# A change to a kernel

A Trainium2 kernel in Tile. Each change is traced through the code before it is run; then its result is given, and at the end why.

## The inputs

From the reference program:

~~~python
D_MODEL = 1024
BATCH = 1
SEQ = 128
DEPTH = 2
DEC_BATCH = 1
DEC_SEQ = 128
PAST_LEN = 128
GRID_W = 64
N_ATTN = 4
DH_ATTN = 64
W_ATTN = N_ATTN * 2 * DH_ATTN
N_FOUR = 4
DG_FOUR = 128
W_FOUR = N_FOUR * DG_FOUR
N_MLSTM = 4
DH_MLSTM = 128
W_MLSTM = N_MLSTM * DH_MLSTM
N_GATE = 4 * N_MLSTM
P_IN = 3 * W_ATTN + W_FOUR + 4 * W_MLSTM + N_GATE
SPLIT_AT = (W_ATTN, 2 * W_ATTN, 3 * W_ATTN, 3 * W_ATTN + W_FOUR,
            3 * W_ATTN + W_FOUR + W_MLSTM, 3 * W_ATTN + W_FOUR + 2 * W_MLSTM,
            3 * W_ATTN + W_FOUR + 3 * W_MLSTM, 3 * W_ATTN + W_FOUR + 4 * W_MLSTM)
N_BRANCH = 3
D_FF = 2816
N_MOD = 9
CHUNK = 64
Q_BLOCK = 128
ROPE_BASE = 10000.0
ROPE_AXIS_PAIRS = DH_ATTN // 4
ATTN_SCALE = DH_ATTN ** -0.5
MLSTM_K_SCALE = DH_MLSTM ** -0.5
EPS = 1e-6
kernel_name = 'hybrid_diffattn_fnet_mlstm_macaron_step'
~~~

The reference program's inputs, by name, type and shape:

~~~text
x_prompt: float32 [1, 128, 1024]
x_sample: float32 [1, 128, 1024]
cache_k: float32 [1, 2, 4, 128, 128]
cache_v: float32 [1, 2, 4, 128, 128]
state_C: float32 [1, 2, 2, 4, 128, 128]
state_n: float32 [1, 2, 2, 4, 128]
state_m: float32 [1, 2, 2, 4]
c: float32 [1, 1024]
c_ctx: float32 [1024]
w_ada: float32 [2, 1024, 9216]
b_ada: float32 [2, 9216]
g_norm: float32 [2, 3, 1024]
w_ffn1_in: float32 [2, 1024, 5632]
w_ffn1_out: float32 [2, 2816, 1024]
w_ffn2_in: float32 [2, 1024, 5632]
w_ffn2_out: float32 [2, 2816, 1024]
w_in: float32 [2, 1024, 4112]
b_mgate: float32 [2, 16]
attn_lambda: float32 [2, 4, 64]
g_attn_sub: float32 [2, 128]
g_mlstm: float32 [2, 128]
w_branch_gate: float32 [2, 1024, 3072]
w_br_attn: float32 [2, 512, 1024]
w_br_four: float32 [2, 512, 1024]
w_br_mlstm: float32 [2, 512, 1024]
w_out: float32 [2, 1024, 1024]
g_final: float32 [1024]
~~~

## The kernel

This version passes the check below. Parts that the changes do not touch are left out, as marked.

~~~python
from contextlib import ExitStack
import math
import numpy as np
import concourse.bass as bass
import concourse.tile as tile
from concourse import mybir
from concourse._compat import with_exitstack
F32 = mybir.dt.float32
F32R = mybir.dt.float32r
BF16 = mybir.dt.bfloat16
AF = mybir.ActivationFunctionType
ALU = mybir.AluOpType
AX = mybir.AxisListType
P = 128
D = 1024
KD = D // P
T = 128
DEPTH = 2
H = 4
DFF = 2816
NF = DFF // P
N_MOD = 9
EPS = 1e-6
GRID_W = 64
ROPE_BASE = 10000.0
NEG = -1e30
MK_SCALE = 128.0 ** -0.5
ATT_SCALE = 64.0 ** -0.5
N_RAW = 6
N_SPLIT = 6
N_BLK = 17
N_T2 = 8
BRANCHES = (1, 0, 2)
VERBOSE = False
# ... lines 35 to 80 left out
    def __init__(self, src, k, f):
        self.src, self.k, self.f = src, k, f
        self.shape = [P, k, f]
        self.tile = None
        self.left = 0
class Unit:
    def __init__(self, chunk, k0, k1, f0, f1, split=True):
        self.chunk, self.k0, self.k1, self.f0, self.f1 = chunk, k0, k1, f0, f1
        self.split = split
        self.hi = self.lo = None
        chunk.left += 1
    def raw(self):
        return self.chunk.tile[:, self.k0:self.k1, self.f0:self.f1]
class Step:
    def __init__(self, fn, units=(), pump=True, lanes=False, ahead=()):
        self.fn, self.units, self.pump, self.lanes = fn, list(units), pump, lanes
        self.ahead = list(ahead)
@with_exitstack
def trunk_kernel(ctx: ExitStack, tc: tile.TileContext, a: dict):
    nc = tc.nc
    PSUM = bass.MemoryType.PSUM
    const = ctx.enter_context(tc.tile_pool(name="const", bufs=1))
    rawp = ctx.enter_context(tc.tile_pool(name="raw", bufs=N_RAW))
    wp = ctx.enter_context(tc.tile_pool(name="wsplit", bufs=N_SPLIT))
    blkp = ctx.enter_context(tc.tile_pool(name="blk", bufs=N_BLK))
    tp = ctx.enter_context(tc.tile_pool(name="tmp", bufs=2))
    psp = ctx.enter_context(tc.tile_pool(name="ps", bufs=1, space=PSUM))
    ctx.enter_context(tc.manual_schedule())
    ve, ac, pe, po = nc.vector, nc.scalar, nc.tensor, nc.gpsimd
    def blk(shape, name, dt=F32):
        return blkp.tile(shape, dt, tag="blk", name=name)
    def tmp(shape, name, dt=F32, bufs=2):
        return tp.tile(shape, dt, tag=name, name=name, bufs=bufs)
    def t2(shape, name, dt=F32):
        return tp.tile(shape, dt, tag="t2", name=name, bufs=N_T2)
    def pm(shape):
        return psp.tile(shape, F32, tag="m", name="pm", bufs=3)
    def pd(shape):
        return psp.tile(shape, F32, tag="d", name="pd", bufs=1)
    def pa(shape):
        return psp.tile(shape, F32, tag="a", name="pa", bufs=2)
    def pb(shape):
        return psp.tile(shape, F32, tag="b", name="pb", bufs=2)
    cst = const.tile([P, C_MF], F32, name="cst")
# ... lines 125 to 127 left out
    bm = cst[0:36, C_BM:C_BM + 4]
    def mm(out, lhsT, rhs, start=True, stop=True):
        pe.matmul(out, lhsT, rhs, start=start, stop=stop)
    def mm3(out, sh, sl, mh, ml, start, stop):
        pe.matmul(out, sh, mh, start=start, stop=False)
        pe.matmul(out, sh, ml, start=False, stop=False)
        pe.matmul(out, sl, mh, start=False, stop=stop)
    def trans(out, in_, n=128):
        pe.transpose(out, in_, ident[:n, :n])
    def flat(t):
        return t.rearrange("p a b -> p (a b)")
    def hilo(src, hi, lo):
        ac.copy(hi, src)
        ve.tensor_sub(lo, src, hi.bitcast(F32))
    G = [slice(0, T), slice(T, 2 * T)]
    par = blk([P, 256], "par")
    xnat = [blk([P, D], f"xnat{g}") for g in range(2)]
    gb = const.tile([36, 3 * DEPTH], F32, name="gb")
    nc.sync.dma_start(out=par, in_=a["par"])
    nc.sync.dma_start(out=cst[:, 0:C_CS], in_=a["cst"][:, 0:C_CS])
    ac.dma_start(out=xnat[0], in_=a["x_prompt"][0])
    ac.dma_start(out=xnat[1], in_=a["x_sample"][0])
    ones = const.tile([P, P], F32, name="ones")
    po.memset(ones, 1.0)
    expo = const.tile([P, 8], F32, name="expo")
    po.memset(expo, -0.5)
    cTp = const.tile([P, KD, 32], F32, name="cTp")
    po.memset(cTp, 0.0)
    po.dma_start(out=gb, in_=a["gb"])
    xT = const.tile([P, KD, 2 * T], F32, name="xT")
    parT = [const.tile([P, 124], F32, name="parT0"), const.tile([P, 112], F32, name="parT1")]
    mods = {}
    for l in range(DEPTH):
        for m in range(N_MOD):
            mods[l, m] = const.tile([P, KD, 2], F32, name=f"mod{l}_{m}")
    gfin = parT[0][:, 96:104]
    gsub = const.tile([P, DEPTH], F32, name="gsub")
    lamn = const.tile([P, DEPTH], F32, name="lamn")
    identb = const.tile([P, P], BF16, name="identb")
    maskb = const.tile([P, 2, P], BF16, name="maskb")
# ... lines 168 to 170 left out
    late = []
    def add(fn, units=(), pump=True, ln=False, ahead=()):
        steps.append(Step(fn, units, pump, ln, ahead))
    def pump_lanes(which=(0, 1, 2)):
        moved = False
        for ln in [lanes[i] for i in which]:
            while ln:
                try:
                    next(ln[0])
                    moved = True
                    break
                except StopIteration:
                    ln.pop(0)
        return moved
    def mid():
        if run["lanes"]:
            pump_lanes((0,))
    def s_params():
        t0 = pa([P, 124])
        trans(t0, par[0:124, 0:128], 124)
        ac.activation(cTp[:, :, 0:2].rearrange("p k g -> p g k"),
                      t0[:, 108:124].rearrange("p (g k) -> p g k", g=2), AF.Silu)
        ve.tensor_copy(parT[0], t0)
        t1 = pa([P, 112])
        trans(t1, par[0:112, 128:256], 112)
        ve.tensor_copy(parT[1], t1)
    late_in = {}
    def s_loads():
        late_in["msk"] = t2([P, 2, P], "msk")
        late_in["lamp"] = t2([P, DEPTH, 4, 64], "lamp")
        po.dma_start(out=late_in["lamp"], in_=a["attn_lambda"].partition_broadcast(P))
        po.dma_start(out=cst[:, C_CS:C_MF], in_=a["cst"][:, C_CS:C_MF])
        po.dma_start(out=late_in["msk"], in_=a["cst"][:, C_MF:C_END].rearrange("p (d t) -> p d t", d=2))
    def s_params2():
        msk, lamp = late_in["msk"], late_in["lamp"]
        for l in range(DEPTH):
            lam_init = 0.8 - 0.6 * math.exp(-0.3 * l)
            ve.tensor_scalar(gsub[:, l:l + 1], parT[0][:, 104 + l:105 + l], 1.0 - lam_init, None,
                             op0=ALU.mult)
        ve.tensor_copy(identb, ident)
        ve.tensor_copy(maskb, msk)
        lpp = t2([P, DEPTH, 2, 64], "lpp")
        ve.tensor_mul(lpp, lamp[:, :, 0:4:2, :], lamp[:, :, 1:4:2, :])
        ls = tmp([P, DEPTH, 2], "ls", bufs=1)
        ve.reduce_sum(ls, lpp, axis=AX.X)
        le = tmp([P, DEPTH, 2], "le", bufs=1)
        ac.activation(le, ls, AF.Exp)
        ve.tensor_sub(lamn, le[:, :, 1], le[:, :, 0])
# ... lines 219 to 221 left out
    def x_in():
        for g in range(2):
            for k4 in range(2):
                t = pm([P, 4, P])
                for i in range(4):
                    trans(t[:, i, :], xnat[g][:, (4 * k4 + i) * P:(4 * k4 + i + 1) * P])
                (ve.tensor_copy if k4 else ac.copy)(xT[:, 4 * k4:4 * k4 + 4, G[g]], t)
    def mod_steps(l, m):
        st = {}
        out = []
        for j in range(4):
            ch = Chunk(a["w_ada"][l, j * 256:(j + 1) * 256, m * D:(m + 1) * D], 2, D)
            u = Unit(ch, 0, 2, 0, D, split=False)
            def fn(u=u, j=j):
                if j == 0:
                    st["ps"] = pd([P, 256])
                raw = u.raw()
                for e in range(2):
                    k = 2 * j + e
                    for q in range(4):
                        mm(st["ps"][32 * q:32 * q + 32, :], cTp[:, k, :],
                           raw[:, e, 256 * q:256 * q + 256], start=(k == 0), stop=(k == KD - 1))
                if j == 3:
                    st["ev"] = tmp([P, 256], "adaev", bufs=1)
                    ac.copy(st["ev"], st["ps"])
            out.append((fn, [u]))
        def post():
            sp_ = pd([P, 2, 8])
            for c in range(2):
                mm(sp_[:, c, :], st["ev"][:, c * P:(c + 1) * P], sel8)
            o = mods[l, m].rearrange("p (q c) g -> p c q g", c=2)
            bT = parT[l][:, m * KD:(m + 1) * KD].unsqueeze(2).to_broadcast([P, KD, 2])
            n = m // 3
            ve.tensor_copy(o, sp_.rearrange("p c (q g) -> p c q g", g=2))
            o = mods[l, m]
            ve.tensor_add(o, o, bT)
            if m % 3 == 1:
                gT = parT[l][:, 72 + n * KD:72 + (n + 1) * KD].unsqueeze(2).to_broadcast([P, KD, 2])
                ve.scalar_tensor_tensor(o, o, 1.0, gT, op0=ALU.add, op1=ALU.mult)
            elif m % 3 == 2 and m != 5:
                ve.tensor_scalar(o, o, 0.5, None, op0=ALU.mult)
        out.append((post, []))
        return out
    class Norm:
        def __init__(self, scale, shift):
            self.scale, self.shift = scale, shift
            self.y = self.sum = self.last = None
        def begin(self, early=True):
            if self.scale is None:
                self.y = [blk([P, 4, 256], f"y{i}") for i in range(2)]
            else:
                self.y = ()
                self.yh = [blk([P, 4, 258], f"yh{i}", F32R) for i in range(2)]
                self.yl = [blk([P, 4, 258], f"yl{i}", F32R) for i in range(2)]
                if early:
                    self.shifts()
        def square(self, k):
            if k == 0:
                self.sum = tmp([P, 256], "nsum", bufs=1)
                ac.activation(self.sum, xT[:, k, :], AF.Square)
                return
            sq = tmp([P, 256], "nsq")
            ac.activation(sq, xT[:, k, :], AF.Square)
            if k < KD - 1:
                po.tensor_add(self.sum, self.sum, sq)
            else:
                self.last = sq
        def block(self, k):
            if self.y is None:
                self.begin()
            i, r = k // 4, k % 4
            if self.scale is None:
                ve.tensor_scalar(self.y[i][:, r, :], xT[:, k, :], gfin[:, k:k + 1], None, op0=ALU.mult)
                return
            y = t2([P, 256], "y")
            ac.activation(y[:, G[0]], xT[:, k, G[0]], AF.Copy, scale=self.scale[:, k, 0:1])
            ve.tensor_scalar(y[:, G[1]], xT[:, k, G[1]], self.scale[:, k, 1:2], None, op0=ALU.mult)
            hilo(y, self.yh[i][:, r, 0:256], self.yl[i][:, r, 0:256])
        def shifts(self, k0=0, k1=KD):
            for i in range(2):
                ks = [k for k in range(k0, k1) if k // 4 == i]
                if ks:
                    r = slice(ks[0] % 4, ks[-1] % 4 + 1)
                    s = self.shift[:, ks[0]:ks[-1] + 1, :]
                    h = self.yh[i][:, r, 256:258]
                    ve.tensor_copy(h, s)
                    ve.tensor_sub(self.yl[i][:, r, 256:258], s, h.bitcast(F32))
        def yk(self, k):
            return self.yh[k // 4][:, k % 4, :], self.yl[k // 4][:, k % 4, :]
        def stats(self):
            ss = pb([P, 2])
            for g in range(2):
                mm(ss[:, g:g + 1], self.sum[:, G[g]], ones[:, 0:1], start=True, stop=False)
                mm(ss[:, g:g + 1], self.last[:, G[g]], ones[:, 0:1], start=False, stop=True)
            var = tmp([P, 2], "var")
            ve.tensor_scalar(var, ss, 1.0 / D, EPS, op0=ALU.mult, op1=ALU.add)
            self.rstd = tmp([P, 2], "rstd")
            po.tensor_tensor(self.rstd, var, expo[:, 0:2], op=ALU.pow)
        def spread(self):
            dg = tmp([P, 2, P], "dg", bufs=1)
            ve.tensor_scalar(dg[:, 0, :], ident, self.rstd[:, 0:1], None, op0=ALU.mult)
            ac.activation(dg[:, 1, :], ident, AF.Copy, scale=self.rstd[:, 1:2])
            bc = pb([P, 256])
            mm(bc, ones, flat(dg))
            self.bc = tmp([P, 256], "bcs", bufs=1)
            ac.copy(self.bc, bc)
        def apply(self):
            uh = [blk([P, 4, 256], f"uh{i}", F32R) for i in range(2)]
            ul = [blk([P, 4, 256], f"ul{i}", F32R) for i in range(2)]
            U.h, U.l = uh, ul
            vs = {}
            for k in range(KD + 1):
                if k < KD:
                    i, r = k // 4, k % 4
                    v = vs[k] = t2([P, 256], "v")
                    ve.tensor_mul(v, xT[:, k, :], self.bc)
                    for g in range(2):
                        ac.activation(v[:, G[g]], v[:, G[g]], AF.Identity, scale=self.scale[:, k, g:g + 1],
                                      bias=self.shift[:, k, g:g + 1])
                    ac.copy(uh[i][:, r, :], v)
                if k > 0:
                    i, r = (k - 1) // 4, (k - 1) % 4
                    ve.tensor_sub(ul[i][:, r, :], vs.pop(k - 1), uh[i][:, r, :].bitcast(F32))
    class U:
        h = l = None
    def uk(k):
        return U.h[k // 4][:, k % 4, :], U.l[k // 4][:, k % 4, :]
    def first_tiles():
        return [pm([P, 258]), pm([P, 258]), pa([P, 258]), pa([P, 258])]
    def first_k(norm, k, us, ps):
        xh, xl = norm.yk(k)
        for u, p_ in zip(us, ps):
            mm3(p_, u.hi[:, k, :], u.lo[:, k, :], xh, xl, k == 0, k == KD - 1)
    def first(norm, us, done):
        ps = first_tiles()
        for k in range(KD):
            first_k(norm, k, us, ps)
            if k == 1:
                norm.stats()
            if k == 3:
                norm.spread()
                pump_split()
        norm.apply()
        done(norm, ps)
    def scaled(norm, p_):
        c = tmp([P, 2], "fc", bufs=4)
        ve.tensor_copy(c, p_[:, 256:258])
        t = t2([P, 256], "ft")
        ve.tensor_mul(t, p_[:, 0:256], norm.bc)
        return t, c
    def b8_units(src, c0):
        ch = Chunk(src[:, c0:c0 + 256], 8, 256)
        return [Unit(ch, 0, 8, i * P, (i + 1) * P) for i in range(2)]
    def prod8(out, u, xk):
        hi, lo = u.hi, u.lo
        for k in range(8):
            xh, xl = xk(k)
            mm3(out, hi[:, k, :], lo[:, k, :], xh, xl, k == 0, k == 7)
            if k == 3:
                mid()
    def residual(k, ps, gate, norm):
        for g in range(2):
            ve.scalar_tensor_tensor(xT[:, k, G[g]], ps[:, G[g]], gate[:, k, g:g + 1], xT[:, k, G[g]],
                                    op0=ALU.mult, op1=ALU.add)
        def rest():
            norm.square(k)
            norm.block(k)
        late.append(rest)
    def ffn_units(l, which, jj):
        w = a[f"w_ffn{which}_in"][l]
        ua, ug = b8_units(w, 256 * jj), b8_units(w, DFF + 256 * jj)
        return [ua[0], ug[0], ua[1], ug[1]]
    def add_ffn(l, which, norm, norm_next, mods_, begun=None):
        w_out = a[f"w_ffn{which}_out"][l]
        gate = mods[l, 2 if which == 1 else 8]
        hT = {}
        def h_tiles(j):
            i = j // 4
            if i not in hT:
                n = min(4, NF - 4 * i)
                hT[i] = (blk([P, n, 256], f"hh{i}", F32R), blk([P, n, 256], f"hl{i}", F32R))
            return hT[i]
        def put(j, n, s):
            hh, hl = h_tiles(j)
            r = j % 4
            late.append(lambda: hilo(s, flat(hh[:, r:r + n, :]), flat(hl[:, r:r + n, :])))
        def first_done(norm, ps):
            for i in range(2):
                ta, ca = scaled(norm, ps[2 * i])
                tg, cg = scaled(norm, ps[2 * i + 1])
                for g in range(2):
                    ac.activation(ta[:, G[g]], ta[:, G[g]], AF.Silu, bias=ca[:, g:g + 1])
                    ve.scalar_tensor_tensor(ta[:, G[g]], tg[:, G[g]], cg[:, g:g + 1], ta[:, G[g]],
                                            op0=ALU.add, op1=ALU.mult)
                put(i, 1, ta)
        n_pair = NF // 2
        p0 = len(steps)
        for jj in range(n_pair):
            if jj == 4 and l == 0 and which == 1:
                add(s_params2)
            if jj == 0:
                if begun is not None:
                    begun(first_done)
                else:
                    us = ffn_units(l, which, 0)
                    add(lambda us=us: first(norm, us, first_done), us)
            else:
                us = ffn_units(l, which, jj)
                st = {}
                for n_, (nm, i) in enumerate((("a", 0), ("a", 1), ("g", 0), ("g", 1))):
                    def fn(nm=nm, u=us[2 * i + (nm == "g")], i=i, st=st, jj=jj):
                        if nm not in st:
                            st[nm] = pm([P, 512])
                        prod8(st[nm][:, i * 256:(i + 1) * 256], u, uk)
                        if i == 1:
                            if nm == "a":
                                st["s"] = t2([P, 512], "silu")
                                ac.activation(st["s"], st["a"], AF.Silu)
                            else:
                                ve.tensor_mul(st["s"], st["s"], st["g"])
                                put(2 * jj, 2, st["s"])
                    add(fn, [us[2 * i + (nm == "g")]])
        spread_into(p0 + 12, len(steps), mods_)
        ks = [(0, 8), (8, 16), (16, 22)]
        for mp in range(4):
            ps = [None, None]
            for k0, k1 in ks:
                ch = Chunk(w_out[k0 * P:k1 * P, mp * 256:(mp + 1) * 256], k1 - k0, 256)
                for i in range(2):
                    u = Unit(ch, 0, k1 - k0, i * P, (i + 1) * P)
                    m = 2 * mp + i
                    def fn(u=u, i=i, m=m, ps=ps, k0=k0, k1=k1):
                        if k0 == 0:
                            ps[i] = pm([P, 256])
                        for k in range(k0, k1):
                            hh, hl = hT[k // 4]
                            mm3(ps[i], u.hi[:, k - k0, :], u.lo[:, k - k0, :], hh[:, k % 4, :],
                                hl[:, k % 4, :], k == 0, k == NF - 1)
                        if k1 == NF:
                            residual(m, ps[i], gate, norm_next)
                    add(fn, [u], pump=not (m == KD - 1 and k1 == NF))
    def add_mixer(l, norm, norm_next, mods_):
        w_in = a["w_in"][l]
        M = {}
        def loads():
            M["zgw"] = tmp([P, KD, 16], "zgw", bufs=1)
            po.dma_start(out=M["zgw"], in_=w_in[:, 4096:4112].rearrange("(k p) f -> p k f", p=P))
        def loads2():
            gh, gl = M["gh"], M["gl"] = blk([P, KD, 100], "zgh", F32R), blk([P, KD, 100], "zgl", F32R)
            po.memset(gh.bitcast(F32), 0.0)
            po.memset(gl.bitcast(F32), 0.0)
            for gi, c0 in enumerate((0, 64, 32, 96)):
                s = M["zgw"][:, :, 4 * gi:4 * gi + 4]
                hi = gh[:, :, c0:c0 + 4]
                ve.tensor_copy(hi, s)
                ve.tensor_sub(gl[:, :, c0:c0 + 4], s, hi.bitcast(F32))
            M["ck"] = blk([P, 2, H, P], "ckv")
            po.dma_start(out=M["ck"][:, 0], in_=a["cache_k"][0, l].rearrange("h s d -> s h d"))
            po.dma_start(out=M["ck"][:, 1], in_=a["cache_v"][0, l].rearrange("h s d -> s h d"))
            M["C0"] = blk([P, 2, H, P], "C0")
            po.dma_start(out=M["C0"], in_=a["state_C"][0, l].rearrange("d h v k -> v d h k"))
        def q_done(norm, ps):
            q = blk([P, H, 256], "q")
            for h in range(H):
                t, c = scaled(norm, ps[h])
                ac.activation(q[:, h, G[0]], t[:, G[0]], AF.Identity, bias=c[:, 0:1])
                ve.tensor_scalar(q[:, h, G[1]], t[:, G[1]], c[:, 1:2], None, op0=ALU.add)
            M["q"] = q
        def bform(name, c0):
            us = b8_units(w_in, c0) + b8_units(w_in, c0 + 256)
            st = {}
            for h in range(H):
                def fn(h=h, u=us[h]):
                    if h == 0:
                        st[1] = blk([P, H, 256], name)
                    if h % 2 == 0:
                        st[0] = pm([P, 512])
                    prod8(st[0][:, (h % 2) * 256:(h % 2 + 1) * 256], u, uk)
                    if h % 2 == 1:
                        dst = flat(st[1][:, h - 1:h + 1, :])
                        if name == "mk":
                            ac.activation(dst, st[0], AF.Copy, scale=MK_SCALE)
                        else:
                            ac.copy(dst, st[0])
                    if h == H - 1:
                        M[name] = st[1]
                add(fn, [us[h]], ln=True)
        def aform(name, c0, dst_fn):
            ps = [None, None]
            st = {}
            for kc in range(2):
                ch = Chunk(w_in[kc * 512:(kc + 1) * 512, c0:c0 + 512], 4, 512)
                for i in range(2):
                    u = Unit(ch, 2 * i, 2 * i + 2, 0, 512)
                    def fn(u=u, k0=4 * kc + 2 * i):
                        if k0 == 0:
                            ps[0], ps[1] = pm([P, 512]), pm([P, 512])
                        for g in range(2):
                            for k in range(k0, k0 + 2):
                                xh, xl = uk(k)
                                wh, wl = u.hi[:, k - k0, :], u.lo[:, k - k0, :]
                                pe.matmul(ps[g], xh[:, G[g]], wh, start=(k == 0), stop=False)
                                pe.matmul(ps[g], xh[:, G[g]], wl, start=False, stop=False)
                                pe.matmul(ps[g], xl[:, G[g]], wh, start=False, stop=(k == 7))
                            if k0 == 6:
                                if g == 0:
                                    st["t"] = dst_fn()
                                t = st["t"]
                                if name == "mv":
                                    ac.copy(t[:, g, :, 0:128], ps[g].rearrange("p (h d) -> p h d", h=H))
                                else:
                                    ac.copy(t[:, g, :], ps[g])
                                if name == "v" and g == 0:
                                    po.dma_start(out=a["new_cache_v"][0, l].rearrange("h s d -> s h d"),
                                                 in_=t[:, 0, :].rearrange("p (h d) -> p h d", h=H))
                                if g == 1:
                                    M[name] = t
                            if g == 0:
                                mid()
                    add(fn, [u], ln=True)
        def v_tile():
            return blk([P, 2, 512], "v")
        def mv_tile():
            t = blk([P, 2, H, 129], "mv")
            po.memset(t[:, :, :, 128:129], 1.0)
            return t
# ... lines 548 to 560 left out
        def attn_lane():
# ... lines 562 to 572 left out
            def rope(t_, src, dst):
                r = t2([P, H, T], "rope")
                ve.tensor_mul(r, t_, sinb)
                ve.tensor_mul(dst, src, cosb)
                ve.tensor_add(dst, dst, r)
            t = pa([P, H, T])
            mm(t, perm, ql)
            yield
            rope(t, ql, ql)
            while "k" not in M:
                yield
            k = M["k"]
            t = pa([P, H, T])
            mm(t, perm, k[:, :, T:])
            yield
            rope(t, k[:, :, T:], kl[:, :, T:])
# ... lines 589 to 596 left out
            def scores(qh, kh, hs, nk):
                nh = len(hs)
                s1, s2 = pa([P, nh, nk]), pa([P, nh, nk])
                for i, h in enumerate(hs):
                    mm(s1[:, i, :], qh(h)[0:64, :], kh(h)[0:64, :])
                    mm(s2[:, i, :], qh(h)[64:128, :], kh(h)[64:128, :])
                return s1, s2
# ... lines 604 to 626 left out
            def tr4(src4):
                t_ = pa([P, 4, P])
                for i in range(4):
                    trans(t_[:, i, :], src4[i])
                return t_
            def ev4(t_):
                o_ = t2([P, 4, P], "pT")
                ac.copy(o_, t_)
                return o_
# ... lines 636 to 735 left out
        def gate_lane():
# ... lines 737 to 756 left out
            def view(t_, d, g):
                s = t_[32 * d:32 * d + 4, G[g]]
                return s if d == 0 else s[:, ::-1]
# ... lines 760 to 799 left out
            for g in range(2):
                M["w"][g] = blk([P, 2, H, T], f"w{g}")
                for d in range(2):
                    E = pb([P, H, T])
# ... lines 804 to 820 left out
        def mlstm_lane():
            while "mk" not in M:
                yield
            q, k, gT, w = M["mq"], M["mk"], M["gT"], M["w"]
            for g in range(2):
                S = pb([P, H, T])
                for h in range(H):
                    mm(S[:, h, :], k[:, h, G[g]], q[:, h, G[g]])
                yield
                for d in range(2):
# ... lines 831 to 838 left out
            for h in range(H):
                t = pb([P, 2, 129])
                mm(t, q[:, h, T:], M["c0t"][:, h])
                yield
                for d in range(2):
                    ac.activation(nB[:, d, h, :], t[:, d, :], AF.Copy,
                                  scale=gT[:, 4, 32 * d + h:32 * d + h + 1])
            while "mv" not in M:
                yield
            mv = M["mv"]
            for d in range(2):
# ... lines 850 to 854 left out
                for h in range(H):
                    mm(t[:, h, :], wv[:, h, :], kn[:, h, :])
                yield
                co = t2([P, H, P], "co")
# ... lines 859 to 861 left out
            for h in range(H):
                mm(t[:, :, h], kn[:, h, :], gT[:, 5, h:36:32])
            yield
            nn = tmp([P, 2 * H], "nn", bufs=1)
            ve.tensor_copy(nn, t.rearrange("p d h -> p (d h)"))
            yield
            t = pb([8, P])
            trans(t, nn)
            yield
            n8 = tmp([8, P], "n8", bufs=1)
            ve.tensor_copy(n8, t)
            po.dma_start(out=a["new_state_n"][0, l].rearrange("d h k -> (d h) k"), in_=n8)
            for g in range(2):
                ha = t2([P, H, P], "ha")
                def combine(t, d, j):
                    hs = slice(2 * j, 2 * j + 2)
                    src = t
                    if g == 1:
                        ve.tensor_add(nB[:, d, hs, :], nB[:, d, hs, :], t)
                        src = nB[:, d, hs, :]
                    dn = tmp([P, 2, 1], "dn")
                    c0 = 32 * d + 2 * j
                    em = gT[:, 2 + g, c0:c0 + 2].unsqueeze(2)
                    ve.scalar_tensor_tensor(dn, src[:, :, 128:129], -1.0, em, op0=ALU.mult, op1=ALU.max)
                    ve.tensor_tensor(dn, dn, src[:, :, 128:129], op=ALU.max)
                    ve.reciprocal(dn, dn)
                    db = dn.to_broadcast([P, 2, P])
                    if d == 0:
                        ve.tensor_mul(ha[:, hs, :], src[:, :, 0:128], db)
                    else:
                        hb = t2([P, 2, P], "hb")
                        ve.tensor_mul(hb, src[:, :, 0:128], db)
                        ve.tensor_add(ha[:, hs, :], ha[:, hs, :], hb)
                prev = None
                for d in range(2):
                    for j in range(2):
                        t = pb([P, 2, 129])
                        for i in range(2):
                            h = 2 * j + i
                            mm(t[:, i, :], w[g][:, d, h, :], mv[:, g, h, :])
                        if prev:
                            combine(*prev)
# ... lines 904 to 906 left out
                yield
                ss = tmp([P, H], "mss")
                junk = tmp([P, P], "junk", bufs=1)
                for h in range(H):
                    ac.activation(junk, ha[:, h, :], AF.Square, accum_out=ss[:, h:h + 1])
                yield
                ve.tensor_scalar(ss, ss, 1.0 / 128, EPS, op0=ALU.mult, op1=ALU.add)
                po.tensor_tensor(ss, ss, expo[:, 0:H], op=ALU.pow)
                yield
                ve.tensor_mul(ha, ha, ss.unsqueeze(2).to_broadcast([P, H, P]))
                yield
                t = pb([P, H, P])
                for h in range(H):
                    trans(t[:, h, :], ha[:, h, :])
                if g == 0:
                    M["bh2"] = blk([P, H, 256], "mh", F32R)
                    M["bl2"] = blk([P, H, 256], "ml", F32R)
                    while "zo" not in M:
                        yield
                    ac.activation(M["zo"], M["zo"], AF.Sigmoid)
                yield
                mo = t2([P, H, T], "mo")
                ve.scalar_tensor_tensor(mo, t, parT[0][:, 106 + l:107 + l], M["zo"][:, :, G[g]],
                                        op0=ALU.mult, op1=ALU.mult)
                yield
                bh, bl = M["bh2"], M["bl2"]
                ac.copy(bh[:, :, G[g]], mo)
                yield
                ve.tensor_sub(bl[:, :, G[g]], mo, bh[:, :, G[g]].bitcast(F32))
                M["ok2"] = g == 1
                yield
        us = b8_units(w_in, 0) + b8_units(w_in, 256)
        add(loads2)
        add(lambda: first(norm, us, q_done), us)
        add(gates)
        bform("k", 512)
        aform("v", 1024, v_tile)
        aform("zf", 1536, lambda: blk([P, 2, 512], "zfour"))
        bform("mq", 2048)
        bform("mk", 2560)
        aform("mv", 3072, mv_tile)
        bform("zo", 3584)
        p0 = len(steps) + 6
        mg = {}
        wb = {0: a["w_br_attn"][l], 1: a["w_br_four"][l], 2: a["w_br_mlstm"][l]}
        wg = a["w_branch_gate"][l]
        for bi, br in enumerate(BRANCHES):
            for mq in range(2):
                chb = Chunk(wb[br][:, mq * 512:mq * 512 + 512], 4, 512)
                sts = [{}, {}]
                for p in range(2):
                    ug = b8_units(wg, br * D + mq * 512 + p * 256)
                    for i in range(2):
                        def fn(i=i, u=ug[i], st=sts[p]):
                            if i == 0:
                                st["g"] = pm([P, 512])
                            prod8(st["g"][:, i * 256:(i + 1) * 256], u, uk)
                            if i == 1:
                                st["s"] = t2([P, 512], "sig")
                                ac.activation(st["s"], st["g"], AF.Sigmoid)
                        add(fn, [ug[i]], ln=True)
                if mq == 0:
                    def drain(br=br):
                        n = 0
                        while not M.get(f"ok{br}") and pump_lanes():
                            n += 1
                        if n and VERBOSE:
                            print("drain", l, br, n)
                    add(drain)
                for p in range(2):
                    def fb(u=Unit(chb, 0, 4, p * 256, p * 256 + 256), st=sts[p], p=p, mq=mq, bi=bi, br=br):
# ... lines 978 to 986 left out
                        r_ = 2 * p
                        if bi == 0 and r_ == 0:
                            mg[mq] = blk([P, 4, 256], f"mg{mq}")
                        dst = flat(mg[mq][:, r_:r_ + 2, :])
                        if bi == 0:
                            ve.tensor_mul(dst, st["s"], p_)
                        else:
                            ve.tensor_mul(st["s"], st["s"], p_)
                            late.append(lambda: ve.tensor_add(dst, dst, st["s"]))
                        if bi == 2:
                            if r_ == 0:
                                mg["h", mq] = blk([P, 4, 256], f"mgh{mq}", F32R)
                                mg["l", mq] = blk([P, 4, 256], f"mgl{mq}", F32R)
                            late.append(lambda: hilo(dst, flat(mg["h", mq][:, r_:r_ + 2, :]),
                                                     flat(mg["l", mq][:, r_:r_ + 2, :])))
                    add(fb, [fb.__defaults__[0]], ln=True)
        def mk_(k):
            return mg["h", k // 4][:, k % 4, :], mg["l", k // 4][:, k % 4, :]
        gate = mods[l, 5]
        for mp in range(4):
            us_ = b8_units(a["w_out"][l], mp * 256)
            for i in range(2):
                def fn(u=us_[i], m=2 * mp + i):
                    p_ = pm([P, 256])
                    prod8(p_, u, mk_)
                    residual(m, p_, gate, norm_next)
                add(fn, [us_[i]], pump=not (mp == 3 and i == 1))
        spread_into(p0, len(steps) - 8, mods_)
        return loads
    def spread_into(lo, hi, mods_):
        lst = [s for l, m in mods_ for s in mod_steps(l, m)]
        n = hi - lo
        for j in range(len(lst) - 1, -1, -1):
            fn, us = lst[j]
            steps.insert(lo + (j + 1) * n // (len(lst) + 1), Step(fn, us))
    norms = {}
    for l in range(DEPTH):
        for n in range(3):
            norms[l, n] = Norm(mods[l, 3 * n + 1], mods[l, 3 * n])
    norms[DEPTH, 0] = Norm(None, None)
    def begin(first_done):
        norm = norms[0, 0]
        us = ffn_units(0, 1, 0)
        w = a["w_ada"][0, :, 0:2 * D].rearrange("(k p) (m j f) -> j p m k f", p=P, m=2, f=P)
        st = {}
        add(s_params)
        def slice_(j, u):
            if j < KD:
                ps = pd([P, 256])
                raw = u.chunk.tile
                for e in range(2):
                    for q in range(4):
                        mm(ps[32 * q:32 * q + 32, :], cTp[:, 2 * q + e, :], raw[:, :, 2 * q + e, :],
                           start=(e == 0), stop=(e == 1))
                ev = t2([P, 2, P], "adaev0")
                ac.copy(flat(ev), ps)
            if j == 0:
                x_in()
                for k in range(KD):
                    norm.square(k)
                norm.begin(early=False)
                norm.stats()
            if j == 1:
                norm.spread()
            if j > 0 and j - 1 < KD:
                k = j - 1
                sp_ = pb([P, 2, 2])
                for m in range(2):
                    mm(sp_[:, m, :], st["ev"][:, m, :], sel)
                bt = parT[0]
                ve.tensor_scalar(mods[0, 0][:, k, :], sp_[:, 0, :], bt[:, k:k + 1], None, op0=ALU.add)
                ve.tensor_scalar(mods[0, 1][:, k, :], sp_[:, 1, :], bt[:, KD + k:KD + k + 1], 1.0,
                                 op0=ALU.add, op1=ALU.add)
                ve.tensor_scalar(mods[0, 1][:, k, :], mods[0, 1][:, k, :], bt[:, 72 + k:73 + k], None,
                                 op0=ALU.mult)
                norm.block(k)
                norm.shifts(k, k + 1)
            if j < KD:
                st["ev"] = ev
            if j > 1:
                k = j - 2
                if k == 0:
                    st["ps"] = first_tiles()
                    while us[3].hi is None:
                        split_one()
                first_k(norm, k, us, st["ps"])
        for j in range(KD + 2):
            if j < KD:
                ch = Chunk([w[j, :, 0], w[j, :, 1]], 2, KD * P)
                ch.shape = [P, 2, KD, P]
                u = Unit(ch, 0, 0, 0, 0, split=False)
                add(lambda j=j, u=u: slice_(j, u), [u], pump=False,
                    ahead=[x.chunk for x in us[2 * j - 2:2 * j:2]] if j in (1, 2) else ())
            elif j == KD:
                add(lambda j=j: slice_(j, None), pump=False)
            else:
                def last(j=j):
                    slice_(j, None)
                    norm.apply()
                    first_done(norm, st["ps"])
                add(last, us)
                add(s_loads)
    for l in range(DEPTH):
        if l == 0:
            add_ffn(0, 1, norms[0, 0], norms[0, 1], [(0, 4), (0, 2), (0, 3)], begin)
        else:
            add_ffn(l, 1, norms[l, 0], norms[l, 1], [])
        pos = len(steps)
        steps.insert(pos - 6, Step(add_mixer(l, norms[l, 1], norms[l, 2],
                                             [(l, 5), (l, 7), (l, 6), (l, 8)])))
        add_ffn(l, 2, norms[l, 2], norms[l + 1, 0],
                [(1, 1), (1, 0), (1, 2), (1, 4), (1, 3)] if l == 0 else [])
    def fin():
        nf = norms[DEPTH, 0]
        nf.stats()
        outs = ("y_prompt", "y_sample")
        for i in range(2):
            for g in range(2):
                t = (pa, pm)[g]([P, 4, P])
                for r in range(4):
                    trans(t[:, r, :], nf.y[i][:, r, G[g]])
                o = t2([P, 4, P], "yo")
                if g == 0:
                    ac.activation(o, t, AF.Copy, scale=nf.rstd[:, g:g + 1])
                else:
                    ve.tensor_scalar(o, t, nf.rstd[:, g:g + 1], None, op0=ALU.mult)
                nc.sync.dma_start(out=a[outs[g]][0, :, i * 512:(i + 1) * 512], in_=flat(o))
    add(fin)
    units, need = [], {}
    for s in steps:
        for c in s.ahead:
            need.setdefault(id(c), (len(units), c))
        for u in s.units:
            at = len(units) - N_SPLIT if u.split else len(units)
            need.setdefault(id(u.chunk), (at, u.chunk))
            if u.split:
                units.append(u)
    chunks = [c for _, c in sorted(need.values(), key=lambda x: x[0])]
    st = {"dma": 0, "raw": 0, "unit": 0, "live": 0}
    def pump_dma():
        while st["dma"] < len(chunks) and st["raw"] < N_RAW:
            c = chunks[st["dma"]]
            t = rawp.tile(c.shape, F32, tag="raw", name=f"raw{st['dma']}")
            if isinstance(c.src, list):
                for i, src in enumerate(c.src):
                    nc.sync.dma_start(out=t[:, i], in_=src)
            else:
                nc.sync.dma_start(out=t, in_=c.src.rearrange("(k p) f -> p k f", p=P))
            c.tile = t
            st["dma"] += 1
            st["raw"] += 1
    def used(u):
        u.chunk.left -= 1
        if u.chunk.left == 0:
            u.chunk.tile = None
            st["raw"] -= 1
            pump_dma()
    def split_one():
        u = units[st["unit"]]
        assert u.chunk.tile is not None
        sh = [P, u.k1 - u.k0, u.f1 - u.f0]
        u.hi = wp.tile(sh, F32R, tag="hi", name="whi")
        u.lo = wp.tile(sh, F32R, tag="lo", name="wlo")
        r = u.raw()
        ac.copy(u.hi, r)
        ve.tensor_sub(u.lo, r, u.hi.bitcast(F32))
        st["unit"] += 1
        st["live"] += 1
        used(u)
    def pump_split():
        while (st["unit"] < len(units) and st["live"] < N_SPLIT
               and units[st["unit"]].chunk.tile is not None):
            split_one()
    pump_dma()
    for s in steps:
        for u in s.units:
            assert u.split or u.chunk.tile is not None
            while u.split and u.hi is None:
                split_one()
        run["lanes"] = s.lanes
        s.fn()
        for u in s.units:
            if u.split:
                st["live"] -= 1
                u.hi = u.lo = None
            else:
                used(u)
        if s.pump:
            pump_split()
        for fn in late:
            fn()
        late.clear()
        if s.lanes:
            pump_lanes((1, 2))
    assert not any(lanes)
_INS = ["x_prompt", "x_sample", "cache_k", "cache_v", "state_C", "attn_lambda", "w_ada", "w_ffn1_in",
        "w_ffn1_out", "w_ffn2_in", "w_ffn2_out", "w_in", "w_branch_gate", "w_br_attn", "w_br_four",
        "w_br_mlstm", "w_out"]
_OUTS = [("y_prompt", (1, T, D)), ("y_sample", (1, T, D)),
# ... lines 1186 to 1188 left out
def _arrays(inputs):
    arrays = {n: np.ascontiguousarray(inputs[n]) for n in _INS}
    arrays["cst"] = _constants()
    arrays["par"], arrays["gb"] = _pack(inputs)
    return arrays
def kernel(**inputs):
    import concourse.bacc as bacc
    from concourse.bass_utils import run_bass_kernel_spmd
    nc = bacc.Bacc("TRN2", target_bir_lowering=False, num_devices=1)
    arrays = _arrays(inputs)
    a = {}
    for n, x in arrays.items():
        a[n] = nc.dram_tensor(n, x.shape, mybir.dt.from_np(x.dtype), kind="ExternalInput").ap()
    for n, shape in _OUTS:
        a[n] = nc.dram_tensor(n, shape, F32, kind="ExternalOutput").ap()
# ... lines 1204 to 1208 left out
~~~

## The check

Each version is built for the chip and then run in the instruction-level simulator with its race detector on. The run must end, and the outputs must be finite and agree with the reference within bounds. A version can fail by a data race, a semaphore race, a deadlock, NaN or inf, wrong values, a read of memory that it has not written, or a refusal by the build. The simulator fills memory that was never written with NaN and refuses most reads of bytes that still belong to an earlier tile. Tile gives a tile its slot at its first write; tiles of one tag take their slots in the order in which the code first writes them, while other ready work may be reordered; a deadlock over slots is found when the kernel is built.

## Change 1, to the kernel above

~~~diff
--- before.py
+++ after.py
@@ -317,12 +317,13 @@
             ve.tensor_scalar(var, ss, 1.0 / D, EPS, op0=ALU.mult, op1=ALU.add)
             self.rstd = tmp([P, 2], "rstd")
             po.tensor_tensor(self.rstd, var, expo[:, 0:2], op=ALU.pow)
-        def spread(self):
-            dg = tmp([P, 2, P], "dg", bufs=1)
+        def diag(self):
+            dg = self.dg = tmp([P, 2, P], "dg", bufs=1)
             ve.tensor_scalar(dg[:, 0, :], ident, self.rstd[:, 0:1], None, op0=ALU.mult)
             ac.activation(dg[:, 1, :], ident, AF.Copy, scale=self.rstd[:, 1:2])
+        def spread(self):
             bc = pb([P, 256])
-            mm(bc, ones, flat(dg))
+            mm(bc, ones, flat(self.dg))
             self.bc = tmp([P, 256], "bcs", bufs=1)
             ac.copy(self.bc, bc)
         def apply(self):
@@ -335,9 +336,10 @@
                     i, r = k // 4, k % 4
                     v = vs[k] = t2([P, 256], "v")
                     ve.tensor_mul(v, xT[:, k, :], self.bc)
-                    for g in range(2):
-                        ac.activation(v[:, G[g]], v[:, G[g]], AF.Identity, scale=self.scale[:, k, g:g + 1],
-                                      bias=self.shift[:, k, g:g + 1])
+                    ac.activation(v[:, G[0]], v[:, G[0]], AF.Identity, scale=self.scale[:, k, 0:1],
+                                  bias=self.shift[:, k, 0:1])
+                    ve.tensor_scalar(v[:, G[1]], v[:, G[1]], self.scale[:, k, 1:2], self.shift[:, k, 1:2],
+                                     op0=ALU.mult, op1=ALU.add)
                     ac.copy(uh[i][:, r, :], v)
                 if k > 0:
                     i, r = (k - 1) // 4, (k - 1) % 4
@@ -356,11 +358,13 @@
         ps = first_tiles()
         for k in range(KD):
             first_k(norm, k, us, ps)
-            if k == 1:
+            if k == 0:
                 norm.stats()
-            if k == 3:
+                pump_split(1)
+            if k == 2:
+                norm.diag()
+                pump_split(1)
                 norm.spread()
-                pump_split()
         norm.apply()
         done(norm, ps)
     def scaled(norm, p_):
@@ -459,7 +463,7 @@
                                 hl[:, k % 4, :], k == 0, k == NF - 1)
                         if k1 == NF:
                             residual(m, ps[i], gate, norm_next)
-                    add(fn, [u], pump=not (m == KD - 1 and k1 == NF))
+                    add(fn, [u], pump=not (mp == 3 and k1 == NF))
     def add_mixer(l, norm, norm_next, mods_):
         w_in = a["w_in"][l]
         M = {}
@@ -936,7 +940,7 @@
                 M["ok2"] = g == 1
                 yield
         us = b8_units(w_in, 0) + b8_units(w_in, 256)
-        add(loads2)
+        add(loads2, pump=False)
         add(lambda: first(norm, us, q_done), us)
         add(gates)
         bform("k", 512)
@@ -1010,7 +1014,7 @@
                     p_ = pm([P, 256])
                     prod8(p_, u, mk_)
                     residual(m, p_, gate, norm_next)
-                add(fn, [us_[i]], pump=not (mp == 3 and i == 1))
+                add(fn, [us_[i]], pump=mp < 3)
         spread_into(p0, len(steps) - 8, mods_)
         return loads
     def spread_into(lo, hi, mods_):
@@ -1029,7 +1033,7 @@
         us = ffn_units(0, 1, 0)
         w = a["w_ada"][0, :, 0:2 * D].rearrange("(k p) (m j f) -> j p m k f", p=P, m=2, f=P)
         st = {}
-        add(s_params)
+        add(s_params, pump=False)
         def slice_(j, u):
             if j < KD:
                 ps = pd([P, 256])
@@ -1047,6 +1051,7 @@
                 norm.begin(early=False)
                 norm.stats()
             if j == 1:
+                norm.diag()
                 norm.spread()
             if j > 0 and j - 1 < KD:
                 k = j - 1
@@ -1076,7 +1081,7 @@
                 ch.shape = [P, 2, KD, P]
                 u = Unit(ch, 0, 0, 0, 0, split=False)
                 add(lambda j=j, u=u: slice_(j, u), [u], pump=False,
-                    ahead=[x.chunk for x in us[2 * j - 2:2 * j:2]] if j in (1, 2) else ())
+                    ahead=[us[j - 1].chunk] if j in (1, 2) else ())
             elif j == KD:
                 add(lambda j=j: slice_(j, None), pump=False)
             else:
@@ -1093,7 +1098,7 @@
             add_ffn(l, 1, norms[l, 0], norms[l, 1], [])
         pos = len(steps)
         steps.insert(pos - 6, Step(add_mixer(l, norms[l, 1], norms[l, 2],
-                                             [(l, 5), (l, 7), (l, 6), (l, 8)])))
+                                             [(l, 5), (l, 7), (l, 6), (l, 8)]), pump=False))
         add_ffn(l, 2, norms[l, 2], norms[l + 1, 0],
                 [(1, 1), (1, 0), (1, 2), (1, 4), (1, 3)] if l == 0 else [])
     def fin():
@@ -1117,7 +1122,7 @@
         for c in s.ahead:
             need.setdefault(id(c), (len(units), c))
         for u in s.units:
-            at = len(units) - N_SPLIT if u.split else len(units)
+            at = max(0, len(units) - N_SPLIT) if u.split else len(units)
             need.setdefault(id(u.chunk), (at, u.chunk))
             if u.split:
                 units.append(u)
@@ -1153,10 +1158,11 @@
         st["unit"] += 1
         st["live"] += 1
         used(u)
-    def pump_split():
-        while (st["unit"] < len(units) and st["live"] < N_SPLIT
+    def pump_split(n=N_SPLIT):
+        while (n > 0 and st["unit"] < len(units) and st["live"] < N_SPLIT
                and units[st["unit"]].chunk.tile is not None):
             split_one()
+            n -= 1
     pump_dma()
     for s in steps:
         for u in s.units:
~~~

### Trace

**Step 1. The diff, hunk by hunk.**
- `Norm.spread` is cut in two. `diag` fills `self.dg` (tag `dg`, one buffer); `spread` does the `ones` matmul into a `pb` bank and the copy to `bcs`.
- `apply`: the sample half `v[:, G[1]]` moves from ScalarE to a VectorE `tensor_scalar` with two per-partition scalars.
- `first`: `stats` moves from k=1 to k=0, `diag` and `spread` from k=3 to k=2; two `pump_split(1)` calls replace one `pump_split()`.
- The `pump` flag is now False for both last `add_ffn` out steps, `loads2`, both last mixer `w_out` steps, `s_params` and the `loads` step.
- `begin`: slice 1 calls `diag` then `spread`; `ahead` becomes `[us[j - 1].chunk]`.
- The `need` key is clamped at 0, which alters the order of `raw` DMAs.
- `pump_split` takes a limit `n`.

**Step 2. `diag` before `spread`.** Is `self.dg` always set? The printed callers are `first` (k=2: `norm.diag()`, `pump_split(1)`, `norm.spread()`) and slice 1. Both call `diag` first. `fin` calls only `nf.stats()` and uses neither. Both halves of dg are written, by `dg[:, 0, :]` on VectorE and `dg[:, 1, :]` on ScalarE, before `mm(bc, ones, flat(self.dg))`. Between them only `hi`/`lo` tiles are allocated, so the single `dg` buffer is not asked for twice. The next norm's `diag` follows the matmul that last reads the old tile. Closed.

**Step 3. The new VectorE operation in `apply`.** The line is `ve.tensor_scalar(v[:, G[1]], v[:, G[1]], self.scale[:, k, 1:2], self.shift[:, k, 1:2], op0=ALU.mult, op1=ALU.add)`. Are the operands legal? All lie in SBUF. Both scalars are [P,1] slices of F32 `mods` tiles, and the Trainium skill's VectorE page asks that two such scalars share a dtype, which they do. The input and output are the same bytes exactly, not a shifted overlap, so a two-port mode reads and writes the same element positions.

The value is scale·in + shift, the same as Identity with scale and bias. Column 1 matches g=1. ScalarE writes columns 0–127 and VectorE columns 128–255; `ac.copy(uh[i][:, r, :], v)` reads both and comes afterwards, and Tile tracks the cross-engine dependency. The number of `t2` tiles per trip is unchanged. Closed.

**Step 4. `stats` at k=0 in `first`.** Are `self.sum` and `self.last` complete when emitted? `residual(7,…)` appends `rest` to `late`; the main loop runs `late` at the end of that step even when `pump` is False, because `if s.pump` guards only `pump_split()`. So `square(7)` and `block(7)` precede `first`.

Can the engines wait in a ring? PE runs the first_k matmuls for k=0, then the `ss` matmuls, which need po's sum and ScalarE's last square, all emitted earlier. VectorE's `var` waits for `ss`; the later split and `dg` come behind it. The matmuls for k=1 need `yh`/`yl` written by `block(1)`, also earlier. No earlier instruction waits on a later one.

PSUM: `first_tiles` takes two `m` and two `a` banks; `ss` and `bc` take the two `b` banks. The tags sum to 3+1+2+2=8 banks, as before. The two columns of `ss` are finished one after the other, so the second `start=True` clears bits of a finished group only. Closed.

**Step 5. Split slots around `first`.** Can more than 6 `hi` tiles live at once? Before the mixer's last two `w_out` steps the pumped lead is live=6: those two units and the next `first`'s four. Step i=0 leaves 5, step i=1 leaves 4, both without a pump. `first` finds its four units split, goes to 5 at k=0 and to 6 at k=2, where `st["live"] < N_SPLIT` would stop any more.

Each new tile reuses the slot of a unit whose matmuls were emitted in earlier steps. After `first`, live is 2 and `pump_split()` refills to 6. The ffn out tail is the same: `mp == 3 and k1 == NF` covers exactly the last two steps, i=0 and i=1. `loads2` adds no units, so live stays 4. The default n=6 never cuts the ordinary pump short. Closed.

**Step 6. The order of the raw chunks.** `us` is [ua0, ug0, ua1, ug1]. For j=1 `us[0].chunk` is the a chunk; for j=2 `us[1].chunk` is the g chunk. With the clamp, keys of 0 keep insertion order: sl0, a, sl1, g, sl2, sl3, sl4 … sl7, then pair 1's a (max(0, 4−6)=0) and g (6−6=0), then pair 2's a with key 2.

First `pump_dma` loads sl0, a, sl1, g, sl2, sl3. Is every tile present at its assert?
- Slice 0 and slice 1 are present; their ends issue sl4 and sl5.
- Slice 2 runs `while us[3].hi is None: split_one()` inside. `s_params` no longer pumps, so four units are split here. a and g are both loaded. Their release issues sl6 and sl7.
- Slice 3 reads index 5, loaded at the start. Slice 7 reads index 9, issued during slice 2.
- `last` finds its four units split. Ten chunks have been released by then, so indices up to 15 have been issued, which cover pairs 1 and 2 and the next chunks.

**Step 7. Slots of `raw` freed out of order.** sl5 is issued after sl1's readers, while a is still unsplit. Could the DMA wait on a? `st["raw"]` counts six, and one slot (sl1's) is free. Even if sl5 took a's slot, the a splits depend on no later slice, and PE and ScalarE reach slice 2 without sl5. No ring forms either way.

**Step 8. Mod chunks and `assert u.split or u.chunk.tile is not None`.** Fewer pumps could leave raw full in front of an unsplit mod chunk. The first mod in ffn1 of layer 0 lands two steps into lo = p0+12 (12 steps from `begin`), with 6 units passed. Ahead of it stand pair 1's remainder and pair 2. By `last` the issued indices 10–15 are a1, g1, a2, g2, the mod chunk and a3, so it is loaded.

Other mods begin at p0+12 in ffn2 and at p0 = `len(steps) + 6` after the mixer's forms, many pumped steps after the unpumped ones; their upper bound is `len(steps)` in ffn2, taken before its out steps are added, and `len(steps) - 8`, before `w_out`, in the mixer. All steps around them still pump. Closed.

**Step 9. The `loads` and `s_params` steps.** `Step(add_mixer(...), pump=False)` binds `pump` by keyword; `units` stays empty. `loads` goes before the six `mp == 3` out steps, whose own first four pump. Any unit left unsplit would be split on demand by the main loop. Delays only.

**Step 10. Slice 1 of `begin`.** `diag` reads `self.rstd`, set by `stats` in slice 0. `spread` takes a `pb` bank and is followed by `sp_`; that sequence of `pb` tiles is as before. The parts left out (`four_lane`, `attn_lane` and others) start after `first` and use none of the renamed parts.

**Step 11. Weighing.** No fault was met. The riskiest new access is the demand split in slice 2 under the new chunk order; it is closed by g standing fourth among the first six loads, with live at 4 afterwards. Next is the two-scalar `tensor_scalar`, legal with equal dtypes and the same arithmetic. The forecast is that the run ends and the values agree.

Verdict before the run: it passes the check (chance of passing: 94 in 100).

### Result

The version passed the check.

## Why change 1 passed

A near version deadlocked:

~~~text
DeadlockException: Deadlock detected!
Tile whi_2839 (needed by I-2841, InstTensorCopy from kernel.py::1156) is waiting for a slot of tag 'hi' of pool 'wsplit' (bufs=6); all of that tag's slots are held by whi_2639, whi_2668, whi_2698, whi_2726, whi_2804, whi_2808.
Tile raw63_2874 (needed by I-2875, InstDMACopy from kernel.py::1139) is waiting for a slot of tag 'raw' of pool 'raw' (bufs=6); all of that tag's slots are held by raw57_2486, raw58_2544, raw59_2602, raw60_2672, raw61_2730, raw62_2812.
If the tiles on a line above must be live at the same time, raise bufs= for their tag or give some of them another tag.
  line 1209, in kernel: with tile.TileContext(nc) as tc:
~~~

From that version to this one:

~~~diff
--- before.py
+++ after.py
@@ -361,8 +361,8 @@
             if k == 0:
                 norm.stats()
-                split_one()
+                pump_split(1)
             if k == 2:
                 norm.diag()
-                split_one()
+                pump_split(1)
                 norm.spread()
         norm.apply()
@@ -941,5 +941,5 @@
                 yield
         us = b8_units(w_in, 0) + b8_units(w_in, 256)
-        add(loads2)
+        add(loads2, pump=False)
         add(lambda: first(norm, us, q_done), us)
         add(gates)
@@ -1099,5 +1099,5 @@
         pos = len(steps)
         steps.insert(pos - 6, Step(add_mixer(l, norms[l, 1], norms[l, 2],
-                                             [(l, 5), (l, 7), (l, 6), (l, 8)])))
+                                             [(l, 5), (l, 7), (l, 6), (l, 8)]), pump=False))
         add_ffn(l, 2, norms[l, 2], norms[l + 1, 0],
                 [(1, 1), (1, 0), (1, 2), (1, 4), (1, 3)] if l == 0 else [])
@@ -1159,8 +1159,9 @@
         st["live"] += 1
         used(u)
-    def pump_split():
-        while (st["unit"] < len(units) and st["live"] < N_SPLIT
+    def pump_split(n=N_SPLIT):
+        while (n > 0 and st["unit"] < len(units) and st["live"] < N_SPLIT
                and units[st["unit"]].chunk.tile is not None):
             split_one()
+            n -= 1
     pump_dma()
     for s in steps:
~~~

The tightest place is the split inside `first`, which emits new `hi` tiles while the four units of `first` are still being read. The rule is from the code: `wsplit` has `N_SPLIT = 6` slots for tag `hi`, and those four are needed until k=7.

Here the last two out steps of ffn1 do not pump, so live falls from 6 to 4. `add(loads2, pump=False)` keeps it at 4, so k=0 makes 5 and k=2 makes 6. `pump_split(1)` also tests `st["live"] < N_SPLIT`, so a seventh cannot be emitted.

The near version pumped after `loads2` and called `split_one()`, which has no such test. Its message shows all six `hi` slots held and `whi_2839` waiting. The likely reading is that four of the holders are the units of `first` and that `whi_2804` and `whi_2808` came from the pump after `loads2`.

The waiting `ac.copy(u.hi, r)` stands on ScalarE ahead of the `dg` activation. The `bc` matmul needs `dg`, and the matmuls that would free the slots follow `bc` on PE. That closes the ring; the waiting `raw63_2874` is likely a consequence. Tile found it while building, so no program existed.

On a chip. No chip run of this version is shown, and a pass in the simulator leaves that open.

The trace in hindsight. The forecast was right. Step 5 decided it: live 4, then 5 and 6, within `N_SPLIT`. One reason in it is false: "`loads2` adds no units, so live stays 4". A step without units still pumps by default, up to 6; `pump=False` is what keeps 4, as the near version shows. Steps 6 and 8 recount correctly: sl7 is index 9, ten chunks are released by `last`, and the mod chunk is index 14. The result settles the doubts of steps 3 and 7 for the simulator. Step 10 rested on left-out lanes for its claim that they start after `first`. Step 2 also has a false detail, "Between them only `hi`/`lo` tiles are allocated": when the split ends a chunk, `used(u)` calls `pump_dma()`, which asks for a `raw` tile as well; the `dg` buffer is still asked for once only, so its conclusion holds.

To carry over. When a tile split is moved into a step that still reads earlier tiles of the same tag, count the live slots on entry, including pumps after steps without units, and check that the call tests the slot limit.
